# A change to a kernel

A Trainium2 kernel in raw Bass. Each change is traced through the code before it is run; then its result is given, and at the end why.

## The inputs

From the reference program:

~~~python
D_MODEL = 1024
BATCH = 1
SEQ = 256
DEPTH = 1
GRID_W = 64
N_META = 16
EPS = 1e-6
NA_HEADS = 8
NA_HEAD_DIM = 64
NA_WIDTH = NA_HEADS * NA_HEAD_DIM
NA_WIN_H = 8
NA_WIN_W = 16
HG_HEADS = 4
HG_DK = 128
HG_DV = 128
HG_KDIM = HG_HEADS * HG_DK
HG_VDIM = HG_HEADS * HG_DV
HG_CHUNK = 16
D_FF = 4 * D_MODEL
IN_SPLIT = (NA_WIDTH, NA_WIDTH, NA_WIDTH,
            HG_KDIM, HG_KDIM, HG_KDIM, HG_VDIM, HG_VDIM,
            D_MODEL, D_MODEL)
IN_COLS = sum(IN_SPLIT)
DEPTH_2 = 2
CHUNK = 64
POOL_WINDOWS = (2, 4, 8, 16)
POOL_GROUP = D_MODEL // 4
POOL_WIDTH = 4 * POOL_GROUP
SGU_LEN = 128
SGU_HEAD_DIM = 128
SGU_WIDTH = D_MODEL
SGU_HEADS = SGU_WIDTH // SGU_HEAD_DIM
GLA_HEADS = 4
GLA_KW = D_MODEL // 2
GLA_VW = D_MODEL
GLA_DK = GLA_KW // GLA_HEADS
GLA_DV = GLA_VW // GLA_HEADS
GLA_RANK = 16
GLA_TAU = 16.0
SB_HEAD_DIM = 128
SB_WIDTH = D_MODEL
SB_HEADS = SB_WIDTH // SB_HEAD_DIM
SB_QBLOCK = 128
EVEN_IN = sum(EVEN_SIZES)
ODD_IN = sum(ODD_SIZES)
N_ODD = DEPTH_2 // 2
def setup_inputs(seed=0):
    out = dict(first_inputs(seed))
    for name, value in second_inputs(seed + 1).items():
        if name != "x":
            out[name + "_2"] = value
    return out
def setup_inputs(seed=0):
    import zlib
    import numpy as np
    out = dict(_drawn_inputs(seed))
    spreads = {}
    factors = {'hg_norm': 3.026,
     'na_rpb': 6.484,
     'hg_lb_logits': 3.232,
     'pool_scale_2': 4.539,
     'sgu_norm_g_2': 8.0,
     'sgu_b_2': 3.517,
     'gla_gate_b_2': 7.006,
     'gla_norm_g_2': 8.0}
    for name, (base, spread) in spreads.items():
        noise = np.random.default_rng([zlib.crc32(name.encode()), seed]).standard_normal(out[name].shape)
        drawn = base * np.exp(spread * noise) if base else spread * noise
        out[name] = __import__('jax').numpy.asarray(drawn.astype(out[name].dtype))
    for name, factor in factors.items():
        out[name] = (out[name] * factor).astype(out[name].dtype)
    return out
~~~

## The kernel

This version passes the check below. Parts that the changes do not touch are left out, as marked.

~~~python
from contextlib import ExitStack
import numpy as np
import concourse.bass as bass
from concourse import mybir
F32 = mybir.dt.float32
F32R = mybir.dt.float32r
U8 = mybir.dt.uint8
ALU = mybir.AluOpType
ACT = mybir.ActivationFunctionType
AX = mybir.AxisListType
EPS = 1e-6
NRAW = 6
# ... lines 13 to 80 left out
    for n, u in enumerate(out):
        res.append(u)
        if ada and (46 <= n < 51 or 71 <= n < 122 and n % 9 in (0, 2, 3, 4, 6, 8) or 140 <= n < 147 and n % 2 == 0
                    or 158 <= n and n % 3 == 0):
            res.append(ada.pop(0))
    assert not ada
    return res
def bc(ap, dims):
    return bass.AP(ap.tensor, ap.offset, [list(ap.ap[0])] + [list(d) for d in dims])
def flat(x):
    return x.rearrange("p a b -> p (a b)")
SHARED = {"gla_act": ("la", "decay", "glr", "go_ln", "go_rs", "go_sq"),
          "gla_dve": ("gla_at", "gla_inv", "gla_keys", "gla_q", "go_copy", "go_gated", "log_a", "lr_neg", "rest", "scan"),
          "gla_pool": ("at_zero", "far_s", "gla_far", "go_normed"),
# ... lines 95 to 101 stand in the diff
          "sgu_dve": ("vn_mean", "vn_norm", "sgu_z", "zu")}
SHARE = {n: k for k, names in SHARED.items() for n in names}
class Counts:
    def __init__(self, sem):
        self.sem, self.sems, self.n, self.last, self.value, self.by = sem, {}, {}, {}, {}, {}
        self.owner, self.known = None, False
    def start(self, owner):
        self.owner = owner
    def of(self, name):
        name = SHARE.get(name, name)
        if name not in self.sems:
            self.sems[name] = self.sem("s_" + name)
        return self.sems[name]
    def up(self, name, *events):
        key = SHARE.get(name, name)
        assert self.by.setdefault(key, self.owner) == self.owner, name
        self.n[key] = self.last[name] = self.n.get(key, 0) + 1
        for ev in events:
            assert not self.known or self.value[name, ev] == self.n[key], (name, ev)
            self.value[name, ev] = self.n[key]
        return self.of(name), 1
    def at(self, name, event):
        return self.of(name), self.value[name, event] if self.known else self.value.get((name, event), 1)
# ... lines 125 to 137 left out
    def wait_ge(self, sem, value):
        if self.reached.get(sem.name, 0) < value:
            self.reached[sem.name] = value
            self.real.wait_ge(sem, value)
    def dma_start(self, *a, **k):
        return self.real.dma_start(*a, **k)
    def matmul(self, *a, **k):
        return self.real.matmul(*a, **k)
# ... lines 146 to 161 left out
    def scalar_tensor_tensor(self, *a, **k):
        return self.real.scalar_tensor_tensor(*a, **k)
# ... lines 164 to 190 left out
    def tiles(self, label, name, c0, c1, start, unit, leave, k0=0, nk=8, width=256, t0=0):
        nb, kn = width // 128, 8 if width == 128 else 4
        for i, (n, q) in enumerate(in_order((c1 - c0) // width, nk // kn, label in BY_TURNS)):
            if (label, i) in self.behind:
                self.behind.pop((label, i))()
            tiles = [t0 + nb * n + b for b in range(nb)]
            if q == 0:
                start(tiles)
            j = self.unit_of[name, k0 + kn * q, c0 + width * n]
            self.feed(j)
            unit(j, kn * q, kn, tiles)
            self.between()
            self.step()
            if kn * (q + 1) == nk:
                leave(tiles)
                self.left |= {(label, t) for t in tiles}
# ... lines 207 to 241 left out
def nothing(*a):
    pass
def build(nc, ws, par, cst, msk, xt, xk, biasd, negwd, late, bsd, wtd, crd, out):
# ... lines 245 to 248 left out
    with ExitStack() as ctx:
        def sbt(stack, name, shape, dt=F32):
            return stack.enter_context(nc.sbuf_tensor(name, shape, dt))
# ... lines 252 to 254 left out
        up, at, now = c.up, c.at, c.now
# ... lines 256 to 263 left out
        B0s = [sbt(ctx, f"B0{n}", [128, 2112], F32R) for n in "hl"]
# ... lines 265 to 277 left out
        sq = [sq0, sq1, sq2, sq3]
# ... lines 279 to 284 left out
        XU = [sbt(pxu, f"XU{n}", [128, 8, 320], F32R) for n in "hl"]
# ... lines 286 to 331 left out
        B1s = [sbt(ph2, f"B1{n}", [128, 2112], F32R) for n in "hl"]
# ... lines 333 to 371 left out
        go2 = flat(gd).rearrange("p (b k n) -> p b k n", b=2, k=8)
        pgl = ExitStack()
        gq = sbt(pgl, "gq", [128, 4, 256])
        gk = sbt(pgl, "gk", [128, 4, 256])
        gv = sbt(pgl, "gv", [128, 2, 1024])
        KI = sbt(pgl, "KI", [128, 4, 256])
        K2 = sbt(pgl, "K2", [128, 4, 128])
        K3 = sbt(pgl, "K3", [128, 4, 128])
        At = [sbt(pgl, f"At{i}", [128, 384]) for i in range(2)]
        glr = sbt(pgl, "glr", [128, 256])
        A1 = sbt(pgl, "A1", [128, 4, 256])
        A2 = sbt(pgl, "A2", [128, 4, 256])
        A3 = sbt(pgl, "A3", [128, 4, 256])
        dl = sbt(pgl, "dl", [128, 4, 4])
# ... lines 386 to 392 stand in the diff
        sbt(psb, "slpad", [128, 48])
        slp = [[sbt(psb, f"sl{n}{i}", [128, 384], F32R) for n in "hl"] for i in range(2)]
        psb.close()
        pho.close()
        ph2.close()
        banks = [ctx.enter_context(nc.psum_tensor(f"bank{i}", [128, 512], F32)) for i in range(8)]
        bank_of = {}
        def bk(*key):
            return banks[bank_of[key]] if c.known or key in bank_of else banks[0]
        AT_ONCE = ("mlp", "even", "fin", "odd")
        ALONE = ("k", "oo2", "zf", "a", "qk", "glr")
        def tile(label, t, n=256):
            if label in ALONE:
                return bk(label, t)[:, 0:n]
            return bk(label.rstrip("0123") if label[:4] == "down" else label, t // 2)[
                :, 256 * (t % 2):256 * (t % 2) + 256]
# ... lines 409 to 427 left out
        def low_at(j):
            return at("low", j)
# ... lines 430 to 501 left out
        def tensor_program(e):
# ... lines 503 to 507 left out
            w = Walk(unit_of, nothing, between)
# ... lines 509 to 524 left out
            def three(dst, a, b, first, last, low_first):
                for n, (i, j) in enumerate([(1, 0), (0, 0), (0, 1)] if low_first else [(0, 1), (0, 0), (1, 0)]):
                    m = e.matmul(dst, a[i], b[j], start=first and n == 0, stop=last and n == 2)
                return m
            def three_wide(dst, a, b, first, last, step=256):
                width = dst.shape[1]
                for n, (i, j) in enumerate([(0, 1), (0, 0), (1, 0)]):
                    for c in range(0, width, step):
                        m = e.matmul(dst[:, c:c + step], a[i], b[j][:, c:c + step], start=first and n == 0 and c == 0,
                                     stop=last and n == 2 and c + step == width)
                return m
            def two_wide(dst, a, b, first, last):
                width = dst.shape[1]
                for n in range(2):
                    for c in range(0, width, 256):
                        m = e.matmul(dst[:, c:c + 256], a, b[n][:, c:c + 256], start=first and n == 0 and c == 0,
                                     stop=last and n == 1 and c + 256 == width)
                return m
            def t_tiles(label, name, c0, c1, X, ready, freed, k0=0, nk=8, n0=0, n1=256, width=256, xk=0, t0=0,
# ... lines 544 to 550 left out
                def unit(j, q, kn, tiles):
# ... lines 552 to 555 left out
                    hi, lo = (x.rearrange("p (k n) -> p k n", n=width) for x in half(j))
# ... lines 557 to 559 left out
                    for k, b, t in todo:
# ... lines 561 to 566 left out
                        m = three(bk(label, t)[:, 0:n1 - n0], (hi[:, k, s], lo[:, k, s]),
# ... lines 568 to 572 left out
                def leave(tiles):
                    for t in tiles:
                        ring_of(t).give((label, t), *freed(t))
# ... lines 576 to 579 left out
            def t_pairs(label, name, c0, c1, X, ready, freed, ring, k0=0, t0=0, group=None, nk=8, n0=0, xk=0):
# ... lines 581 to 586 left out
                def unit(j, q, kn, tiles):
                    e.wait_ge(*low_at(j))
                    hi, lo = (x.rearrange("p (k n) -> p k n", n=256) for x in half(j))
                    for k in range(4):
                        for event in ready(xk + q + k):
                            e.wait_ge(*at(*event))
                        for b, t in enumerate(tiles):
                            s = slice(128 * b, 128 * b + 128)
                            m = three(of(tile(label, t)), (hi[:, k, s], lo[:, k, s]),
# ... lines 596 to 598 left out
                def leave(tiles):
                    if ends:
                        ring.give((base, tiles[0] // 2), *[event for t in tiles for event in freed(t)])
                w.tiles(label, name, c0, c1, start, unit, leave, k0, nk, t0=t0)
            def t_rows(label, name, c0, c1, X, ready, freed, tokens):
# ... lines 604 to 606 left out
                def unit(j, q, kn, width, col):
                    e.wait_ge(*low_at(j))
                    hi, lo = (x.rearrange("p (k n) -> p k n", n=width) for x in half(j))
                    for b, (t0, t1) in enumerate(tokens):
                        for k in range(kn):
# ... lines 612 to 614 left out
                            if t0 == META2:
                                e.wait_ge(*at("meta2", 0))
                                m = two_wide(bk(label, col, b)[0:t1 - t0, 0:width], XAh[:, q + k, t0:t1],
                                             (lo[:, k, :], hi[:, k, :]), q + k == 0, last)
                            else:
                                m = three_wide(bk(label, col, b)[0:t1 - t0, 0:width],
                                               (X[0][:, q + k, t0:t1], X[1][:, q + k, t0:t1]),
                                               (hi[:, k, :], lo[:, k, :]), q + k == 0, last,
# ... lines 623 to 626 left out
                def leave(col):
                    for b in range(len(tokens)):
                        main.give((label, col, b), *freed(b, col))
                w.rows(label, name, c0, c1, start, unit, leave)
            def square_sum(site, k, *freed):
                if k == 5 or site in AT_ONCE:
                    side.take("sums", site)
                e.wait_ge(*(at("sq_add", (site, k)) if k == 5 or site in AT_ONCE else at("sq", (site, k))))
# ... lines 635 to 656 left out
            def mean_squares():
                units.append(0)
                if len(units) == 3:
# ... lines 660 to 664 left out
                    e.matmul(ps[:, 0:272], cst_("ones"), sq[0][:, :], start=True, stop=True).then_inc(
# ... lines 666 to 832 left out
            def pool_product(n):
                j = unit_of["pool_w", 4 * n, 0]
                e.wait_ge(*low_at(j))
                hi, lo = (x.rearrange("p (k n) -> p k n", n=256) for x in half(j))
                for t in range(4 * n, 4 * n + 4):
# ... lines 838 to 840 left out
                    for k in range(2):
                        e.wait_ge(*at("p_high", 2 * g + k))
                        e.wait_ge(*at("p_low", 2 * g + k))
                        kk = 2 * (g % 2) + k
                        m = three(tile("pw", t), (hi[:, kk, s], lo[:, kk, s]),
# ... lines 846 to 955 left out
                    for n in range(2):
                        m = e.matmul(bk("glr", 0)[:, 0:258], w2[:, k, :], F0[1 - n][:, k, 0:258],
                                     start=k == 0 and n == 0, stop=k == 7 and n == 1)
                m.then_inc(*up("mm", ("glr", 0), ("unit", j)))
            def low_rank_done(tiles):
                side.give(("glr", 0), ("glr_norm", 0))
            w.behind["qk", 2] = lambda: w.tiles("glr", "odd_in", 2048, 2176, lambda tiles: side.take("glr", 0), low_rank,
                                                low_rank_done, width=128)
            first("qk", "odd_in", F0, "odd")
            sums.clear()
            t_rows("gv", "odd_in", 1024, 2048, X, X_of("odd"), lambda b, col: [("gv", (col, b))], HALVES)
            w.steps = 2
            t_tiles("gcd", "odd_in", 5136, 7184, X, X_of("odd"), lambda t: [("silu", ("gcd", t))])
            w.drain()
# ... lines 970 to 982 stand in the diff
                e.wait_ge(*at("sb_high", hh))
                e.wait_ge(*at("sb_low", hh))
                e.wait_ge(*at("neg", 0))
                hi, lo = slp[hh % 2]
                for n, part in enumerate((lo, hi)):
                    e.matmul(ps[:, 0:384], neg[:, 128:256], part[:, :], start=n == 0, stop=False)
                    m = e.matmul(ps[:, 128:256], neg[:, 0:128], part[:, 256:384], start=False,
                                 stop=n == 1)
                m.then_inc(*up("after", hh))
                side.give(("after", hh), ("sb_sum", hh))
                yield
                ps = side.take("sov", hh)
                e.wait_ge(*at("sb_w", hh))
                e.wait_ge(*at("sb_v", (p, 1)))
                e.matmul(ps[:, 0:256], vv[:, 0, 128 * j:128 * j + 128], zs[hh % 3][:, 0:256], start=True, stop=False)
                e.matmul(ps[:, 128:256], vv[:, 1, 128 * j:128 * j + 128], zs[hh % 3][:, 256:384], start=False,
                         stop=True).then_inc(*up("sov", hh))
                side.give(("sov", hh), ("yb1", hh))
# ... lines 1001 to 1009 stand in the diff
            t_tiles("oo0", "odd_out", 0, 1024, (B0h, B0l), lambda k: [("ya1_high", k), ("ya1_low", k)],
                    lambda t: [("h_oo", (0, t))])
            w.drain()
            def last_sum(k):
                for b in range(2):
                    n = slice(128 * b, 128 * b + 128)
                    if k == 5:
                        side.take("sums", ("out", b))
                        e.wait_ge(*at("sq_add", ("out", 5)))
                    else:
                        e.wait_ge(*at("sq", ("out", 6) if k == 6 else ("out", 7, b)))
                    e.matmul(bk("sums", ("out", b))[:, n], cst_("ones"), sq_of("out", 0 if k == 5 else k)[:, n],
                             start=k == 5, stop=k == 7).then_inc(*up("sums", ("out", k, b)))
            def first_six():
# ... lines 1024 to 1032 left out
        def scalar_program(e):
# ... lines 1034 to 1050 left out
            w = Walk(unit_of, feed_for, nothing)
# ... lines 1052 to 1066 left out
            def tiles(label, name, c0, c1, leave, **k):
                w.tiles(label, name, c0, c1, nothing, nothing, leave, **k)
            def tanh_of(label, t, ps, event):
                n = thr.take()
                e.wait_ge(*at("mm", (label, t)))
                e.activation(th[n][:, 0:ps.shape[1]], ps, ACT.Tanh, scale=0.5).then_inc(*up("tanh", event))
# ... lines 1073 to 1075 left out
                def leave(ts):
                    for t in ts:
                        n = tanh_of(label, t, tile(label, t), (label, t))
                        thr.give(n, ("silu", (label, t)))
                return leave
            def to(label, dst, name, event, scale=None, n=256):
                def leave(ts):
                    for t in ts:
                        e.wait_ge(*at("mm", (label, t)))
                        if scale is None:
                            e.copy(dst(t), tile(label, t, n)).then_inc(*up(name, event(t)))
                        else:
                            e.mul(dst(t), tile(label, t, n), scale(t)).then_inc(*up(name, event(t)))
                return leave
            def square(site, k, event, scale=1.0):
                n = squares.take()
                e.wait_ge(*at(*event))
                e.activation(sq[n][:, 0:256], h[:, k, 16:272], ACT.Square, scale=scale).then_inc(*up("sq", (site, k)))
# ... lines 1094 to 1102 left out
            def rsqrt(site, ps, N, after, rs=rsB):
                e.wait_ge(*at(*after))
                e.activation(lnb[:, 0:N], ps, ACT.Ln, bias=EPS, scale=1.0 / 1024).then_inc(*up("ln", site))
                e.wait_ge(*now("ln"))
                e.activation(rs[:, 0:N], lnb[:, 0:N], ACT.Exp, scale=-0.5).then_inc(*up("rs", site))
            def unnormed_high(site, dst, k, event, scale):
                e.wait_ge(*at(*event))
                e.activation(dst[:, k, 0:256], h[:, k, 16:272], ACT.Identity, scale=scale).then_inc(
                    *up("xu_high", (site, k)))
            def shift_high(dst, layer):
                e.copy(dst[:, :, 256:258], bc(adaT[:, layer, 0:8], [[1, 8], [0, 2]])).then_inc(
# ... lines 1114 to 1119 left out
            def shifted(label, t, dst, name):
                e.wait_ge(*at(label + "_scaled", t))
                e.activation(dst, dst, ACT.Identity, bias=shc[:, t:t + 1]).then_inc(*up(name, t))
            table(LN_SET)
            e.wait_ge(one["par"], 16)
            for k in range(8):
                e.wait_ge(x_sem[k // 2], 16)
                e.activation(XUh[:, k, 0:272], hK[:, k, :], ACT.Identity, scale=par_("norm_mix", k)).then_inc(
# ... lines 1128 to 1133 left out
            for k in range(8):
                e.activation((vt[k // 2 % 3] if k % 2 else sq[k // 2])[:, :], hK[:, k, :], ACT.Square).then_inc(
                    *up("sq", ("mix", k)))
# ... lines 1137 to 1155 left out
            tiles("k", "w_in", 512, 1024, nothing)
            tiles("q", "w_in", 0, 512, nothing)
# ... lines 1158 to 1195 left out
                def leave(col):
                    for b in range(3):
                        d, n = (M[0:32, :], 32) if b == 0 else (N[:, b - 1, :], 128)
                        e.wait_ge(*at("mm", (label, col, b)))
                        if b == 0:
                            e.wait_ge(*at("meta_zero", "rows"))
                        e.copy(d, bk(label, col, b)[0:n, :]).then_inc(*up(label, (col, b)))
                return leave
            def rows(label, name, c0, c1, leave):
                w.rows(label, name, c0, c1, nothing, nothing, leave)
# ... lines 1206 to 1212 left out
                def leave(ts):
                    for t in ts:
                        thr.give(tanh_of(label, t, tile(label, t, N), (label, t)), ("gates", (label, t)))
# ... lines 1216 to 1224 left out
            e.activation(flat(gna[:, 0:4, :]), crow[:, :], ACT.Tanh, scale=0.5).then_inc(*up("par", "c"))
            def recurrence():
# ... lines 1227 to 1261 left out
                for hh in range(4):
                    n = squares.take()
                    e.wait_ge(*at("ro_copy", hh))
                    e.activation(sq[n][:, 0:256], oS[hh], ACT.Square).then_inc(*up("ro_sq", hh))
# ... lines 1266 to 1270 left out
                for r in range(2):
                    v = flat((SF if r == 0 else EP)[0][:, :, :])
                    e.wait_ge(*at("ro_sum", 2 * r + 1))
                    e.activation(v, bk("rsum", r)[:, :], ACT.Ln, bias=EPS, scale=1.0 / 128).then_inc(*up("ro_ln", r))
                    e.wait_ge(*now("ro_ln"))
                    e.activation(v, v, ACT.Exp, scale=-0.5).then_inc(*up("ro_rs", r))
# ... lines 1277 to 1285 left out
            def g20(ts):
                for t in ts:
# ... lines 1288 to 1290 left out
                    dst = gna[:, t - 4, :] if t < 12 else ghg[:, t - 12, :]
                    e.wait_ge(*at("mm", ("g20", t)))
                    e.activation(dst, tile("g20", t), ACT.Tanh, scale=0.5).then_inc(*up("tanh", ("gate", t)))
            tiles("g20", "w_in", 3584, 5632, g20)
            w.steps = 2
            tiles("na", "w_na_out", 0, 1024, nothing, nk=4)
# ... lines 1297 to 1313 left out
                def leave(ts):
                    for t in ts:
                        n = thr.take()
                        e.wait_ge(*at("mm", (label, t)))
                        e.activation(th[n][:, 0:256], tile(label, t), ACT.Relu).then_inc(*up("relu", (g, t)))
                        th_at[label, t] = n
                        thr.give(n, ("u2", (g, t)))
                    for t in ts:
                        m = u_slots.take()
                        e.wait_ge(*at("relu", (g, t)))
                        e.activation(u2[m][:, :], th[th_at[label, t]][:, 0:256], ACT.Square).then_inc(
                            *up("u2", (g, t)))
                        e.wait_ge(*now("u2"))
                        e.wait_ge(*at("mm", u_end[g]))
                        e.copy(u_parts(g)[0][:, t, 0:256], u2[m][:, :]).then_inc(*up("u_high", (g, t)))
                        u_at[g, t] = m
                        u_slots.give(m, ("u_low", (g, t)))
                return leave
            def up0_out(ts):
                up_to("up0", 0)(ts)
                if ts[0] == 4:
                    e.wait_ge(*at("sums", ("mlp", 7)))
                    e.activation(lnb[:, 0:256], bk("sums", "mlp")[:, 0:256], ACT.Ln, bias=EPS,
                                 scale=1.0 / 1024).then_inc(*up("ln", "mlp"))
                    e.wait_ge(*now("ln"))
                    e.wait_ge(*at("xn", ("mix", 7)))
                    e.activation(rs2[:, :], lnb[:, 0:256], ACT.Exp, scale=-1.0).then_inc(*up("rs", "mlp"))
# ... lines 1341 to 1343 left out
                    e.activation(nfs[:, :], nfs[:, :], ACT.Exp, scale=0.5).then_inc(*up("par", "final"))
# ... lines 1345 to 1356 left out
            for g in range(4):
# ... lines 1358 to 1361 left out
                tiles(f"down{g}", "w_down", 0, 1024, down_out if g == 3 else nothing, k0=8 * g)
            def scaled_even():
                for step in range(1, 11):
                    if step == 2:
                        e.wait_ge(*at("sums", ("even", 7)))
                        e.activation(lnb[:, 0:256], bk("sums", "even")[:, 0:256], ACT.Ln, bias=EPS * EPS,
                                     scale=1.0 / 1024).then_inc(*up("ln", "even"))
                        e.wait_ge(*now("ln"))
                        e.activation(r12[:, :], lnb[:, 0:256], ACT.Exp, scale=-0.5).then_inc(*up("rs", "even"))
# ... lines 1371 to 1378 left out
            tiles("a", "even_in", 0, 1024, nothing)
# ... lines 1380 to 1388 left out
            def straight(label, dst):
                def leave(col):
                    for b in range(2):
                        e.wait_ge(*at("mm", (label, col, b)))
                        e.copy(dst(col, b), bk(label, col, b)[:, :]).then_inc(*up(label, (col, b)))
# ... lines 1394 to 1407 left out
            def ga_out(ts):
                if ts[0] == 0:
                    e.wait_ge(*at("vn_mean", 1))
                    e.activation(ss[:, :, 4:5], ss[:, :, 4:5], ACT.Ln, bias=EPS, scale=1.0 / 1024).then_inc(
                        *up("vn_rs", "ln"))
                    e.wait_ge(*now("vn_rs"))
                    e.activation(ss[:, :, 5:6], ss[:, :, 4:5], ACT.Exp, scale=-0.5).then_inc(*up("vn_rs", "rs"))
# ... lines 1415 to 1423 left out
            tiles("u", "even_in", 1024, 1536, nothing)
            pool_product(0)
            tiles("u", "even_in", 1536, 2048, nothing, t0=4)
# ... lines 1427 to 1456 left out
            def odd_first():
                a2 = [flat(wide(A2, g)) for g in range(2)]
                for step in range(1, 12):
# ... lines 1460 to 1470 left out
                    for g in range(2):
# ... lines 1472 to 1478 left out
                        if step == 9 + g:
                            e.wait_ge(*at("la", ("abs", g)))
                            e.activation(a2[g], a2[g], ACT.Exp, scale=-1.0).then_inc(*up("la", ("exp", g)))
# ... lines 1482 to 1484 left out
            def gla():
                a1, a2, a3, ki = ([flat(wide(x, g)) for g in range(2)] for x in (A1, A2, A3, KI))
                def growing(g):
                    e.wait_ge(*at("scan", g))
                    e.activation(a1[g], a3[g], ACT.Exp, scale=1.0 / 16).then_inc(*up("decay", ("up", g)))
                    e.activation(flat(wide(dl, g)),
                                 wide(A3, g).rearrange("p h (c t) -> p (h c) t", t=64)[:, :, 63:64].rearrange(
                                     "p c o -> p (c o)"), ACT.Exp, scale=1.0 / 16).then_inc(*up("decay", ("ends", g)))
                def rest_of(g):
                    e.activation(ki[g], a3[g], ACT.Exp, scale=-1.0 / 16).then_inc(*up("decay", ("down", g)))
                    e.wait_ge(*at("rest", g))
                    e.activation(a2[g], a2[g], ACT.Exp, scale=1.0 / 16).then_inc(*up("decay", ("rest", g)))
# ... lines 1497 to 1505 left out
                for hh in range(4):
# ... lines 1507 to 1509 left out
                    for v in range(2):
                        e.wait_ge(*at("go_copy", hh))
                        e.activation(sq[ns[v]][:, 0:256], oG[hh][:, 256 * v:256 * v + 256], ACT.Square).then_inc(
# ... lines 1513 to 1520 left out
                for r in range(2):
                    v = flat(wide(A1, r))
                    e.wait_ge(*at("go_sum", 2 * r + 1))
                    e.activation(v, bk("gsum", r)[:, :], ACT.Ln, bias=EPS, scale=1.0 / 256).then_inc(*up("go_ln", r))
                    e.wait_ge(*now("go_ln"))
                    e.activation(v, v, ACT.Exp, scale=-0.5).then_inc(*up("go_rs", r))
# ... lines 1527 to 1538 left out
            w.behind["qk", 2] = lambda: tiles("glr", "odd_in", 2048, 2176, nothing, width=128)
            tiles("qk", "odd_in", 0, 1024, nothing)
# ... lines 1541 to 1549 left out
            def breaking(hh):
                z, l = zs[hh % 3], sl[hh % 3]
                e.wait_ge(*at("sz", hh))
                if hh >= 3:
                    e.wait_ge(*at("sov", hh - 3))
                e.copy(z[:, :], bk("sz", hh)[:, 0:384]).then_inc(*up("sb_z", hh))
                e.wait_ge(*now("sb_z"))
                if hh >= 3:
                    e.wait_ge(*at("sb_low", hh - 3))
                e.activation(l[:, :], z[:, :], ACT.Abs).then_inc(*up("sb_s", (hh, 0)))
                e.wait_ge(*now("sb_s"))
                e.activation(l[:, :], l[:, :], ACT.Exp, scale=-1.0).then_inc(*up("sb_s", (hh, 1)))
                e.wait_ge(*now("sb_s"))
                e.activation(l[:, :], l[:, :], ACT.Ln, bias=1.0).then_inc(*up("sb_s", (hh, 2)))
                e.wait_ge(*at("sb_l", hh))
                if hh >= 2:
                    e.wait_ge(*at("after", hh - 2))
                e.copy(slp[hh % 2][0][:, :], l[:, :]).then_inc(*up("sb_high", hh))
                yield
                e.wait_ge(*at("sb_masked", hh))
                e.activation(z[:, :], z[:, :], ACT.Exp).then_inc(*up("sb_w", hh))
                yield
                late_high(hh)
                yield
            def late_high(hh):
                e.wait_ge(*at("yb1", hh))
# ... lines 1576 to 1593 stand in the diff
                tiles(f"sq{p}", "odd_in", 2064 + 256 * p, 2320 + 256 * p, sb_to(f"sq{p}", qq, "sb_q", 128 ** -0.5))
                tiles(f"sk{p}", "odd_in", 3088 + 256 * p, 3344 + 256 * p, sb_to(f"sk{p}", kk, "sb_k", 1.0))
                rows(f"sv{p}", "odd_in", 4112 + 256 * p, 4368 + 256 * p, sb_rows)
                w.side.append(in_turn(breaking(2 * p), breaking(2 * p + 1)))
            tiles("oo0", "odd_out", 0, 1024, nothing)
            w.drain()
            def oo_out(ts):
                for t in ts:
                    if t == 7:
                        n = squares.take()
                        sq_at["out", 7] = n
                        for b in range(2):
                            e.wait_ge(*at("h_oo", (1, 7, b)))
                            e.activation(sq[n][:, 128 * b:128 * b + 128], h[:, 7, 16 + 128 * b:144 + 128 * b],
                                         ACT.Square).then_inc(*up("sq", ("out", 7, b)))
                    else:
                        square("out", t, ("h_oo", (1, t)))
                        e.activation(gc[:, t, :], h[:, t, 16:272], ACT.Identity, scale=par_("final_g", t)).then_inc(
# ... lines 1612 to 1615 left out
            for b in range(2):
                n = slice(128 * b, 128 * b + 128)
                e.wait_ge(*at("sums", ("out", 7, b)))
                e.activation(lnb[:, n], bk("sums", ("out", b))[:, n], ACT.Ln, bias=EPS, scale=1.0 / 1024).then_inc(
                    *up("ln", ("out", b)))
                e.wait_ge(*now("ln"))
                e.activation(rsB[:, n], lnb[:, n], ACT.Exp, scale=-0.5).then_inc(*up("rs", ("out", b)))
        def vector_program(e):
            c.start("dve")
            feed = Feed(items)
            def feed_for(j):
                for i, u, it in feed.until(j + 1 + AHEAD):
                    if it[0] == "m":
                        e.wait_ge(*at("high", u))
                        hi, lo = half(u)
                        c = slice(512 if u == 0 else 0, 1024)
                        e.tensor_tensor(lo[:, c], slot(i)[:, c], hi[:, c].bitcast(F32), ALU.subtract).then_inc(
                            *up("low", u))
                        if it[5] == 128:
                            hi, lo = (z.rearrange("p (k n) -> p k n", n=16)[:, 1::2, :] for z in (hi, lo))
                            e.wait_ge(*now("low"))
                            e.tensor_copy(hi, lo).then_inc(*up("beside", 0))
# ... lines 1638 to 1653 left out
            w = Walk(unit_of, feed_for, nothing)
# ... lines 1655 to 1664 left out
            def low(dst, v, high, name, event):
                e.wait_ge(*at(*high))
                e.tensor_tensor(dst[1], v, dst[0].bitcast(F32), ALU.subtract).then_inc(*up(name, event))
            def unnormed_low(site, dst, k, gain):
                e.wait_ge(*at("xu_high", (site, k)))
                e.scalar_tensor_tensor(dst[1][:, k, 0:256], h[:, k, 16:272], gain, dst[0][:, k, 0:256].bitcast(F32),
                                       ALU.mult, ALU.subtract).then_inc(*up("xu_low", (site, k)))
            def shift_low(dst, layer):
                e.wait_ge(*at("shift_high", layer))
                e.tensor_tensor(dst[1][:, :, 256:258], bc(adaT[:, layer, 0:8], [[1, 8], [0, 2]]),
                                dst[0][:, :, 256:258].bitcast(F32), ALU.subtract).then_inc(*up("shift_low", layer))
            def shifted_tokens(site, layer, gain, rs, step):
                def low_of(k):
                    e.wait_ge(*at("xa_high", (site, k)))
                    e.scalar_tensor_tensor(XAl[:, k, 16:272], va[k % 3], adaT[:, layer, k:k + 1],
                                           XAh[:, k, 16:272].bitcast(F32), ALU.add, ALU.subtract).then_inc(
# ... lines 1681 to 1695 left out
            def times_norm(label, t, dst, rs):
                e.wait_ge(*at("mm", (label, t)))
                e.tensor_copy(shc[:, t:t + 1], bk(label, t)[:, 256:257])
                e.tensor_tensor(dst, bk(label, t)[:, 0:256], rs, ALU.mult).then_inc(*up(label + "_scaled", t))
# ... lines 1700 to 1702 left out
            for k in range(8):
                e.wait_ge(x_sem[k // 2], 16)
                e.wait_ge(*at("xu_high", ("mix", k)))
                e.scalar_tensor_tensor(XUl[:, k, 0:272], hK[:, k, :], par_("norm_mix", k), XUh[:, k, 0:272].bitcast(F32),
                                       ALU.mult, ALU.subtract).then_inc(*up("xu_low", ("mix", k)))
                if k == 0:
                    e.wait_ge(*at("first_high", 0))
                    hi, lo = half(0)
                    e.tensor_tensor(lo[:, 0:512], slot(0)[:, 0:512], hi[:, 0:512].bitcast(F32), ALU.subtract).then_inc(
# ... lines 1712 to 1714 left out
            for k in range(0, 8, 2):
                v = take_vt("mean", k)
                e.wait_ge(*at("sq", ("mix", k + 1)))
                e.tensor_tensor(sq[k // 2][:, :], sq[k // 2][:, :], v[:, :], ALU.add).then_inc(*up("sq_pair", k))
# ... lines 1719 to 1721 left out
                if k:
# ... lines 1723 to 1725 left out
                    e.tensor_tensor(sq[0][:, :], sq[0][:, :], sq[k // 2][:, :], ALU.add).then_inc(*up("sq_sum", k))
            def scaled():
                def low_of(k):
                    low((XAh[:, k, 0:272], XAl[:, k, 0:272]), vt_of("mix", k)[:, :], ("xa_high", ("mix", k)), "xa_low",
# ... lines 1730 to 1749 left out
            def tiles(label, name, c0, c1, leave, **k):
                w.tiles(label, name, c0, c1, nothing, nothing, leave, **k)
            def rows(label, name, c0, c1):
                w.rows(label, name, c0, c1, nothing, nothing, nothing)
            def silu(label, dst):
                def leave(ts):
                    for t in ts:
                        silu_of(label, t, dst(t), (label, t))
                return leave
            def silu_of(label, t, dst, event):
                e.wait_ge(*at("tanh", (event[0], event[1] | 1)))
                e.scalar_tensor_tensor(dst, th_of(event)[:, 0:256], 1.0, tile(label, t), ALU.add,
# ... lines 1762 to 1783 left out
            for i in (1, 2):
                e.tensor_tensor(LB[i], lb4[:, :, i - 1, :], LB[0], ALU.subtract).then_inc(*up("lb", ("diff", i)))
# ... lines 1786 to 1798 left out
            def attention():
# ... lines 1800 to 1818 left out
                for s in range(10):
# ... lines 1820 to 1834 left out
                    if s >= 2:
                        yield
                        if s % 2:
                            p = s // 2 - 1
                            e.wait_ge(*at("na_high", p))
                            e.tensor_tensor(by_eights(B0l[:, p, :]), eights(bk("pv", p)[:, 0:256]),
                                            by_eights(B0h[:, p, :].bitcast(F32)), ALU.subtract).then_inc(
# ... lines 1842 to 1845 left out
            def gates(label, d, f_, k_):
                def leave(ts):
                    o = 16 if d == 0 else 0
                    for t in ts:
                        tt = th_of((label, t))
                        e.wait_ge(*at("tanh", (label, t)))
                        e.wait_ge(*at("lb", "nkc"))
                        todo = [(f_[:, t, :], tt[:, o:o + 256], "fb", "fa"), (k_[:, t, :], tt[:, o:o + 256], "nkc", "kc")]
                        if d == 0:
                            todo += [(fm[:, 0, t, :], tt[:, 0:16], "fb", "fa"), (fm[:, 1, t, :], tt[:, 0:16], "nkc", "kc")]
                        for dst, x, by, plus in todo:
                            x = e.tensor_scalar(dst, x, lbc(by, d, t), lbc(plus, d, t), ALU.mult, ALU.add)
                        x.then_inc(*up("gates", (label, t)))
# ... lines 1859 to 1924 left out
            def hg_low(hh):
                low((B0h[:, 4 + hh, 0:256], B0l[:, 4 + hh, 0:256]), oS[hh], ("hg_high", hh), "hg_low", hh)
# ... lines 1927 to 1944 left out
            def hg_mix(ts):
# ... lines 1946 to 1954 left out
                for t in ts:
                    low((XAh[:, t, 16:272], XAl[:, t, 16:272]), gna[:, t, :], ("x2_high", t), "x2_low", t)
            tiles("hg", "w_hg_out", 0, 1024, hg_mix, nk=4)
            def add_to_h(label, name, event, scale):
                def leave(ts):
                    for t in ts:
                        ps = tile(label, t)
                        e.wait_ge(*at("mm", (label, t)))
                        e.scalar_tensor_tensor(h[:, t, 16:272], ps, scale(t), h[:, t, 16:272], ALU.mult,
                                               ALU.add).then_inc(*up(name, event(t)))
# ... lines 1965 to 1970 left out
            def up_low(g):
                def leave(ts):
                    for t in ts:
                        hi, lo = u_parts(g)
                        low((hi[:, t, 0:256], lo[:, t, 0:256]), u2_of(g, t)[:, :], ("u_high", (g, t)), "u_low", (g, t))
# ... lines 1976 to 1994 left out
            for g in range(4):
# ... lines 1996 to 2003 left out
                tiles(f"down{g}", "w_down", 0, 1024, down_out if g == 3 else nothing, k0=8 * g)
# ... lines 2005 to 2013 left out
            tiles("a", "even_in", 0, 1024, nothing)
            def pool_side():
                for g in range(4):
# ... lines 2017 to 2039 left out
                    e.scalar_tensor_tensor(p[:, :, :], cur[:, :, 16:272], 1.0 / (2 << g), src[:, :, 16:272], ALU.mult,
                                           ALU.subtract).then_inc(*up("pf_s", (g, 0)))
# ... lines 2042 to 2046 left out
                    e.tensor_tensor(p[:, :, 0:16], p[:, :, 0:16], src[:, :, 16:32], ALU.subtract).then_inc(
                        *up("pf", g))
                    yield
                    for n in range(2):
                        low((B1h[:, 2 * g + n, 0:256], B1l[:, 2 * g + n, 0:256]), p[:, n, :], ("p_high", 2 * g + n),
# ... lines 2052 to 2059 left out
            def late(name, j, n):
                hi, lo = (B0, B1)[n]
                low((hi[:, j, 0:256], lo[:, j, 0:256]), vt_of(name, j)[:, 0:256], (name + "_high", j),
# ... lines 2063 to 2166 left out
            def log_decay(g):
# ... lines 2168 to 2170 left out
                e.tensor_tensor(x, flat(wide(A1, g)), x, ALU.subtract).then_inc(*up("log_a", g))
# ... lines 2172 to 2175 left out
            def gla():
                a1, a2, q, k, ki = ([flat(wide(x, g)) for g in range(2)] for x in (A1, A2, gq, gk, KI))
                def queries(g):
# ... lines 2179 to 2181 left out
                    e.tensor_tensor(wide(A2, g).rearrange("p h (c t) -> p (h c) t", t=64), ends,
                                    wide(A3, g).rearrange("p h (c t) -> p (h c) t", t=64), ALU.subtract).then_inc(
# ... lines 2184 to 2204 left out
                def masked(hh):
# ... lines 2206 to 2210 left out
                    for po in (0, 64):
                        dst = A[po:po + 64, :].rearrange("p (a c) -> p a c", c=64)[:, po // 64::4, :]
                        e.tensor_tensor(dst, ps[po:po + 64, 0:128].rearrange("p (a c) -> p a c", c=64),
# ... lines 2214 to 2240 left out
            def gla_low(j):
                low((B0h[:, j, 0:256], B0l[:, j, 0:256]), oG[j // 2][:, 256 * (j % 2):256 * (j % 2) + 256],
                    ("ya1_high", j), "ya1_low", j)
            w.side += [odd_first(), gla()]
            w.behind["qk", 2] = lambda: tiles("glr", "odd_in", 2048, 2176, nothing, width=128)
            tiles("qk", "odd_in", 0, 1024, nothing)
# ... lines 2247 to 2254 left out
            def breaking(hh):
                z, l = zs[hh % 3], sl[hh % 3]
                e.wait_ge(*at("sb_s", (hh, 2)))
                e.scalar_tensor_tensor(l[:, :], z[:, :], 0.0, l[:, :], ALU.max, ALU.add).then_inc(*up("sb_plus", hh))
                e.wait_ge(*now("sb_plus"))
                dg = l[:, :].rearrange("p (a c) -> p a c", c=128)[:, 0::2, :]
                e.tensor_tensor(dg, dg, bc(cst_("strict"), [[0, 2], [1, 128]]), ALU.mult).then_inc(*up("sb_l", hh))
                hi, lo = slp[hh % 2]
                e.wait_ge(*at("sb_high", hh))
                e.tensor_tensor(lo[:, :], l[:, :], hi[:, :].bitcast(F32), ALU.subtract).then_inc(*up("sb_low", hh))
                yield
                e.wait_ge(*at("after", hh))
                e.tensor_tensor(z[:, :], bk("after", hh)[:, 0:384], z[:, :], ALU.add).then_inc(*up("sb_sum", hh))
                dz = z[:, :].rearrange("p (a c) -> p a c", c=128)[:, 0::2, :]
                e.wait_ge(*now("sb_sum"))
                e.tensor_tensor(dz, dz, bc(cst_("negsb"), [[0, 2], [1, 128]]), ALU.add).then_inc(*up("sb_masked", hh))
                yield
                v = take_vt("yb1", hh)
                e.wait_ge(*at("sov", hh))
                e.wait_ge(*at("silu", ("gcd", 8 + hh)))
                e.scalar_tensor_tensor(v[:, 0:256], bk("sov", hh)[:, 0:256], 0.5, gd[:, hh, :], ALU.mult,
                                       ALU.mult).then_inc(*up("yb1", hh))
                free_vt(("yb1", hh), ("yb1_low", hh))
                owed.append(hh)
                if len(owed) > 1:
# ... lines 2280 to 2287 stand in the diff
            tiles("oo0", "odd_out", 0, 1024, add_to_h("oo0", "h_oo", lambda t: (0, t), gate1))
            w.drain()
            while owed:
                late("yb1", owed.pop(0), 1)
            for t in range(8):
                e.wait_ge(*at("h_oo", (0, t)))
            tiles("oo1", "odd_out", 0, 768, add_to_h("oo1", "h_oo", lambda t: (1, t), gate1), k0=8)
            def last_pair(ts):
                add_to_h("oo2", "h_oo", lambda t: (1, t), gate1)(ts[:-1])
                e.wait_ge(*at("mm", ("oo2", 7)))
                for b in range(2):
                    x = h[:, 7, 16 + 128 * b:144 + 128 * b]
                    e.scalar_tensor_tensor(x, tile("oo2", 7)[:, 128 * b:128 * b + 128], gate1(7), x, ALU.mult,
                                           ALU.add).then_inc(*up("h_oo", (1, 7, b)))
# ... lines 2302 to 2313 left out
        def gpsimd_program(e):
            c.start("pool")
            w = Walk(unit_of, nothing, nothing)
            def tiles(label, name, c0, c1, leave=nothing, **k):
                w.tiles(label, name, c0, c1, nothing, nothing, leave, **k)
            def rows(label, name, c0, c1):
                w.rows(label, name, c0, c1, nothing, nothing, nothing)
            def squares(*sites):
                def leave(ts):
                    for site in sites:
                        for t in ts:
                            if 1 <= t < (8 if site in AT_ONCE else 6):
                                a, b = sq_of(site, 0), sq_of(site, t)
                                e.wait_ge(*at("sq", (site, t)))
                                if t > 1:
                                    e.wait_ge(*at("sq_add", (site, t - 1)))
                                e.tensor_tensor(a[:, 0:256], a[:, 0:256], b[:, 0:256], ALU.add).then_inc(
                                    *up("sq_add", (site, t)))
# ... lines 2332 to 2431 left out
            for g in range(4):
# ... lines 2433 to 2436 left out
                tiles(f"down{g}", "w_down", 0, 1024, squares("even") if g == 3 else nothing, k0=8 * g)
# ... lines 2438 to 2448 left out
            w.rows("vn", "even_in", 2048, 3072, nothing, nothing, lambda col: squares("fin")((6, 7) if col else range(6)))
# ... lines 2450 to 2507 left out
            for p in range(4):
                tiles(f"sq{p}", "odd_in", 2064 + 256 * p, 2320 + 256 * p)
                tiles(f"sk{p}", "odd_in", 3088 + 256 * p, 3344 + 256 * p)
# ... lines 2511 to 2515 left out
        def sq_of(*key):
            return sq[sq_at.get(key, 0)]
# ... lines 2518 to 2621 left out
~~~

## The check

Each version is built for the chip and then run in the instruction-level simulator with its race detector on. The run must end, and the outputs must be finite and agree with the reference within bounds. A version can fail by a data race, a semaphore race, a deadlock, NaN or inf, wrong values, a read of memory that it has not written, or a refusal by the build. The simulator fills memory that was never written with NaN and refuses most reads of bytes that still belong to an earlier tile.

## Change 1, to the kernel above

~~~diff
--- before.py
+++ after.py
@@ -95,7 +95,7 @@
           "recurrence_act": ("ro_ln", "ro_rs", "ro_sq", "at_meta", "at_off"),
           "recurrence_pool": ("fq", "hm", "hm_s"),
           "breaking_act": ("sb_s", "sb_v", "sb_w", "sb_z"),
-          "breaking_dve": ("sb_l", "sb_masked", "sb_plus", "sb_sum"),
+          "breaking_dve": ("sb_qlow", "sb_klow", "sb_l", "sb_masked", "sb_plus", "sb_sum"),
           "setup_dve": ("lb", "vs", "masks", "gain"),
           "attention_dve": ("most", "score", "share"),
           "sgu_act": ("vn_rs", "vn_sum"),
@@ -386,7 +386,11 @@
         oG = [flat(z[:, 2 * i:2 * i + 2, :]) for z in (A2, A3) for i in range(2)]
         pgl.close()
         psb = ExitStack()
-        kqv = [[sbt(psb, f"{n}{i}", [128, 2, 256]) for n in ("sq_", "sk_", "sv_")] for i in range(3)]
+        sqp_ = [[sbt(psb, f"sq{n}{i}", [128, 2, 256], F32R) for n in "hl"] for i in range(2)]
+        svp = [sbt(psb, f"sv_{i}", [128, 2, 256]) for i in range(2)]
+        sbt(psb, "skpad", [128, 16])
+        skp = [[sbt(psb, f"sk{n}{i}", [128, 2, 256], F32R) for n in "hl"] for i in range(2)]
+        sbt(psb, "zspad", [128, 48])
         zs = [sbt(psb, f"zs{i}", [128, 384]) for i in range(3)]
         sl = [sbt(psb, f"sl{i}", [128, 384]) for i in range(3)]
         neg = sbt(psb, "neg", [128, 256], F32R)
@@ -970,13 +974,14 @@
             w.steps = 1
             def breaking(hh):
                 j, p = hh % 2, hh // 2
-                qq, kk, vv = kqv[p % 3]
+                qq, kk, vv = sqp_[p % 2], skp[p % 2], svp[p % 2]
                 ps = side.take("sz", hh)
-                e.wait_ge(*at("sb_q", hh))
-                e.wait_ge(*at("sb_k", hh))
-                e.matmul(ps[:, 0:256], kk[:, j, 0:128], qq[:, j, :], start=True, stop=True)
-                e.matmul(ps[:, 256:384], kk[:, j, 128:256], qq[:, j, 128:256], start=True,
-                         stop=True).then_inc(*up("sz", hh))
+                e.wait_ge(*at("sb_qlow", hh))
+                e.wait_ge(*at("sb_klow", hh))
+                for c, n in ((0, 0), (256, 128)):
+                    m = three(ps[:, c:c + 256 - n], [x[:, j, n:n + 128] for x in kk], [x[:, j, n:256] for x in qq],
+                              True, True, True)
+                m.then_inc(*up("sz", hh))
                 side.give(("sz", hh), ("sb_z", hh))
                 yield
                 ps = side.take("after", hh)
@@ -1001,9 +1006,9 @@
                 yield
             for p in range(4):
                 t_tiles(f"sq{p}", "odd_in", 2064 + 256 * p, 2320 + 256 * p, X, X_of("odd"),
-                        lambda t: [("sb_q", 2 * p + t)])
+                        lambda t: [("sb_qlow", 2 * p + t)])
                 t_tiles(f"sk{p}", "odd_in", 3088 + 256 * p, 3344 + 256 * p, X, X_of("odd"),
-                        lambda t: [("sb_k", 2 * p + t)])
+                        lambda t: [("sb_klow", 2 * p + t)])
                 t_rows(f"sv{p}", "odd_in", 4112 + 256 * p, 4368 + 256 * p, X, X_of("odd"),
                        lambda b, col: [("sb_v", (p, b))], HALVES)
                 w.side.append(in_turn(breaking(2 * p), breaking(2 * p + 1)))
@@ -1576,18 +1581,20 @@
                 e.wait_ge(*at("mm", b_end["yb1"]))
                 e.copy(B1h[:, hh, 0:256], vt_of("yb1", hh)[:, 0:256]).then_inc(*up("yb1_high", hh))
             for p in range(4):
-                qq, kk, vv = kqv[p % 3]
+                qq, kk, vv = sqp_[p % 2][0], skp[p % 2][0], svp[p % 2]
                 def sb_to(label, dst, name, scale):
                     def leave(ts):
                         for t in ts:
                             e.wait_ge(*at("mm", (label, t)))
-                            if p >= 3:
-                                e.wait_ge(*at("sov", 2 * p - 5))
+                            if p >= 2:
+                                e.wait_ge(*at("sz", 2 * p - 3))
                             e.mul(dst[:, t, :], tile(label, t), scale).then_inc(*up(name, 2 * p + t))
                     return leave
                 def sb_rows(col):
                     for b in range(2):
                         e.wait_ge(*at("mm", (f"sv{p}", 0, b)))
+                        if p >= 2:
+                            e.wait_ge(*at("sov", 2 * p - 3))
                         e.copy(vv[:, b, :], bk(f"sv{p}", 0, b)[:, 0:256]).then_inc(*up("sb_v", (p, b)))
                 if p == 0:
                     e.wait_ge(*at("go", 3))
@@ -2280,8 +2287,17 @@
                     late("yb1", owed.pop(0), 1)
                 yield
             for p in range(4):
-                tiles(f"sq{p}", "odd_in", 2064 + 256 * p, 2320 + 256 * p, nothing)
-                tiles(f"sk{p}", "odd_in", 3088 + 256 * p, 3344 + 256 * p, nothing)
+                def sb_low(label, dst, name, scale):
+                    def leave(ts):
+                        for t in ts:
+                            hi, lo = (x[:, t, :] for x in dst)
+                            e.wait_ge(*at("sb_" + name, 2 * p + t))
+                            e.scalar_tensor_tensor(lo, tile(label, t), scale, hi.bitcast(F32), ALU.mult,
+                                                   ALU.subtract).then_inc(*up(f"sb_{name}low", 2 * p + t))
+                    return leave
+                tiles(f"sq{p}", "odd_in", 2064 + 256 * p, 2320 + 256 * p,
+                      sb_low(f"sq{p}", sqp_[p % 2], "q", 128 ** -0.5))
+                tiles(f"sk{p}", "odd_in", 3088 + 256 * p, 3344 + 256 * p, sb_low(f"sk{p}", skp[p % 2], "k", 1.0))
                 rows(f"sv{p}", "odd_in", 4112 + 256 * p, 4368 + 256 * p)
                 w.side.append(in_turn(breaking(2 * p), breaking(2 * p + 1)))
             e.wait_ge(*at("ada_out", (1, 2)))
~~~

### Trace

1. Hunks in order.
 - `SHARED`: `sb_qlow` and `sb_klow` join the `breaking_dve` counter.
 - Allocation: nine fp32 `kqv` tiles become `sqp_` (2 slots, high and low, F32R), `svp` (2 slots), `skpad`, `skp` (2 slots, high and low) and `zspad`. `zs`, `sl`, `neg` and `slp` move.
 - TensorE `breaking`: waits on `sb_qlow` and `sb_klow`, and runs two calls of `three` into the `sz` bank.
 - TensorE `t_tiles` for `sq`/`sk`: the banks are freed by the low events.
 - ScalarE: high parts go to slot `p % 2`. The wait from `p >= 2` is on `sz` of 2p-3, and `sb_rows` gains a wait on `sov` of 2p-3.
 - VectorE: new `sb_low` leaves read PSUM tiles `sq{p}`/`sk{p}` and write the low parts.

2. Counter. Could the shared name be raised by two engines? `up` asserts one owner per key. Only `vector_program` raises `sb_qlow`/`sb_klow`, the same owner as `sb_l` and `sb_sum`. `now("sb_plus")` and `now("sb_sum")` still follow their own `up`, with no leave between. One VectorE queue is strict FIFO, so values rise in order and a higher shared value cannot be met early. `sb_q` and `sb_k` stay with ScalarE.

3. Products in `breaking`. Pass (c, n) = (0, 0): dst `ps[:, 0:256]`, keys `[:, j, 0:128]`, queries `[:, j, 0:256]`. Pass (256, 128): dst `ps[:, 256:384]`, keys 128:256, queries 128:256. These match the old blocks. `low_first` gives (1,0), (0,0), (0,1), with start on the first and stop on the third. The second start clears the bank's bits, but the first group has finished and its data stays. All operands are F32R in SBUF. The arithmetic is sound.

4. Low values. High is `mul(tile, scale)` rounded into F32R. Low is `tile * scale - hi.bitcast(F32)`, with `scale` 128 ** -0.5 for q and 1.0 for k, the same constants on both engines. There is one PSUM tensor input and one SBUF input, which VectorE allows. The loop closures run inside the same trip of `p`, so `p` is right.

5. Reuse of slots. At p = 2, slot 0 held p = 0, heads 0 and 1. ScalarE waits `sz` 1, the later of the two, before overwriting the high parts. At p = 3 it waits `sz` 3. VectorE's low write waits `sb_q` 4 (p = 2, t = 0), raised after that ScalarE wait, so the order carries over. V: p = 2 waits `sov` 1, which follows the reads by `sov` 0 on TensorE, where matmuls complete in order.

6. Could the new waits deadlock? The side for p = 0 is appended after `sv0` and runs during p = 1, which has two units each for `sq1` and `sk1` plus rows. Each head has three TensorE yields, so six steps. `sz` 1 should be issued before `sq2` leaves. `in_turn` and the row units are left out, so this cannot be fully closed; nothing printed shows a cycle.

7. Placement in bytes per partition from the start of `pgl`. Old `kqv` is 9 × 2048 = 18432. The new block is 8192 + 4096 + 64 + 8192 + 192 = 20736, which is 2304 more. New `zs` runs 20736 to 25344, `sl` to 29952, `neg` to 30976, and `slp` from 31168 to 37312. In `pgl`, `At` ends at 27648, `glr` at 28672, `A1` at 32768, `A2` at 36864 and `A3` at 40960. The block stays inside the earlier peak, so growth costs no space.

8. Aliases. `neg` used to cover exactly `glr` (27648 to 28672). It now covers part of `A1`, which holds the `go_rs` scales until the gated output is formed. Does the writer of `neg` wait for that? Its writer is in a part left out, so the question stays open. The end of `slp` now also enters `A3`, by 448 bytes, and more of `A2`, which hold `oG`. The ScalarE write of `slp` waits `sb_l`, raised by VectorE after its own `gla_low` reads if these are drained first. The VectorE write of the low part waits `sb_high`. That part looks ordered.

9. New PSUM reads. Which bank holds each tile? `sq0` is not in `ALONE`, so `tile(label, t)` returns `bk(label, t // 2)[:, 256 * (t % 2):...]`. Tiles 0 and 1 are the halves of one 2 KiB bank, on all 128 partitions.

10. ScalarE for p = 0: `mul` of tile 0 raises `sb_q` 0, then `mul` of tile 1 reads columns 256:512 of the same bank. VectorE: `e.wait_ge(*at("sb_" + name, 2 * p + t))` with t = 0 is met by `sb_q` 0, then `scalar_tensor_tensor` reads columns 0:256 of that bank. Does anything hold it until `mul` of tile 1 ends? The only wait is for event 0. ScalarE waits for `mm` of tile 1 and, from p = 2, for `sz`, and none of these concerns VectorE. So the ScalarE read of tile 1 and the VectorE read of tile 0 are unordered and start from nearly the same moment.

11. Is read against read a conflict? The Trainium skill's PSUM page says ScalarE and VectorE on one bank and quadrant at the same time raise a collision even when both read disjoint columns. The kernel's own `silu_of` has the same shape and waits `at("tanh", (event[0], event[1] | 1))`, that is, for the odd tile's tanh before VectorE touches even the even tile. `sb_low` has no such `| 1`.

12. Other trips. t = 1 on VectorE waits `sb_q` 2p+1, after both ScalarE reads, so it is clean. The pattern recurs for `sk0` and for every p: eight pairs, each with one open read pair. VectorE may arrive late at some while inside `breaking`, but at p = 0 little stands in its way. The bank's release waits on `sb_qlow` of both tiles, which follow the ScalarE reads, so TensorE does not overwrite early.

13. Weighing. Values, slot reuse and the counter hold up. The unordered ScalarE and VectorE reads of one bank in the `sq`/`sk` leaves are the first fault to be met, with the moved `neg` over `A1` as a second possible race. The forecast is a PSUM bank conflict reported at the first `sq0` pair or soon after. The remaining doubt is whether the checker counts two reads.

Verdict before the run: it fails with a data race (chance of passing: 27 in 100).

### Result

The version failed with a data race.

~~~text
PsumBankConflict: PSUM bank conflict (core 0): DVE READ(bank2) and the earlier Activation READ(bank2) both use PSUM bank 2, partitions 0-31, and nothing orders them: the earlier instruction is Activation instruction #741 and engine DVE is only synchronized with Activation instructions through #740.
Prior Instruction I-9928 : ACT Activation out=[dt.float32r@sqh0_set+256:[[512, 128], [1, 256]]] in=[dt.float32@bank2_set+256:[[512, 128], [1, 256]], 0, 0.08838834764831845, 0] func=ActivationFunctionType.Identity  update:S[s_sb_q]++1
Current Instruction I-12017 : DVE TensorScalarPtr wait:S[s_sb_q]>=1 out=[dt.float32r@sql0_set:[[512, 128], [1, 256]]] in=[dt.float32@bank2_set:[[512, 128], [1, 256]], 0.08838834764831845, dt.float32@sqh0_set:[[512, 128], [1, 256]]] op0=AluOpType.mult reverse0=False op1=AluOpType.subtract reverse1=False apply_transpose=False is_tensor_scalar_addr=False is_scalar_tensor_tensor=True is_tensor_tensor_scan=False negate_second_output=False  update:S[s_breaking_dve]++1
~~~

## Why change 1 failed

Another version passed the same check. Against the failing version:

~~~diff
--- before.py
+++ after.py
@@ -2291,7 +2291,7 @@
                     def leave(ts):
                         for t in ts:
                             hi, lo = (x[:, t, :] for x in dst)
-                            e.wait_ge(*at("sb_" + name, 2 * p + t))
+                            e.wait_ge(*at("sb_" + name, 2 * p + 1))
                             e.scalar_tensor_tensor(lo, tile(label, t), scale, hi.bitcast(F32), ALU.mult,
                                                    ALU.subtract).then_inc(*up(f"sb_{name}low", 2 * p + t))
                     return leave
~~~

`sq0` is not in `ALONE`, so `tile(label, t)` puts tiles 0 and 1 in the two halves of one bank. ScalarE runs `e.mul` on tile 0, raising `sb_q` to 1, then `e.mul` on tile 1, reading columns 256 to 511. The new VectorE leave waits only `at("sb_" + name, 2 * p + t)`. For p = 0, t = 0 that is `s_sb_q >= 1`, met by the first `mul`. VectorE then reads columns 0 to 255 of bank2 while ScalarE may still read the other half.

The message names this pair. I-9928 reads `bank2_set+256` and writes `sqh0_set+256`; I-12017 reads `bank2_set` after a wait for 1. VectorE is ordered behind ScalarE through #740, and the open read is #741.

The repair waits for event `2 * p + 1` for both tiles. The second `mul` raises it on completion, so both ScalarE reads are over first. That cures the fault for q and k at every p.

The deciding rule is in the message and in the Trainium skill's page "PSUM — Partial Sum Buffer": two engines may not use one bank and quadrant together, two reads of disjoint columns included. By that page a chip raises `PSUM_COLLISION` and the readers mostly get wrong data, so an overlap would harm a chip too (not run).

The trace in hindsight. Steps 9 to 11 decided it: one bank for both tiles, a wait for event 0 only, and reads counting against reads. The contrast with `event[1] | 1` in `silu_of` pointed at the missing wait. The recounted numbers hold: 20736 bytes for the new block, `neg` from 29952 to 30976, `slp` ending at 37312, 448 bytes into `A3`, eight pairs.



Step 6 rested on the left-out `in_turn`, and step 8 on the left-out writer of `neg`. The passing version keeps both the waits and the layout, so its pass settles both for the simulator: no deadlock, no race on `neg`. The message settles step 13's doubt about two reads.

To carry over. When a second engine is given a read of a PSUM tile that shares a bank with a neighbouring tile, check that its wait covers the first engine's last access to the whole bank, reads included, and not only the access to its own columns.
